# A change to a kernel

A Trainium2 kernel in Tile. Each change is traced through the code before it is run; then its result is given, and at the end why.

## The inputs

From the reference program:

~~~python
D_MODEL = 2048
BATCH = 1
SEQ = 256
DEPTH = 2
N_MIXERS = 2
N_SSD_LAYERS = (DEPTH + 1) // 2
N_DSA_LAYERS = DEPTH // 2
DN_ALPHA = (2.0 * DEPTH) ** 0.25
DN_BETA = (8.0 * DEPTH) ** -0.25
LN_EPS = 1e-5
RMS_EPS = 1e-6
SSD_EXPAND = 2
SSD_D_INNER = SSD_EXPAND * D_MODEL
SSD_HEAD_DIM = 64
SSD_N_HEADS = SSD_D_INNER // SSD_HEAD_DIM
SSD_N_GROUPS = 8
SSD_HEADS_PER_GROUP = SSD_N_HEADS // SSD_N_GROUPS
SSD_D_STATE = 128
SSD_D_CONV = 4
SSD_CHUNK = 256
SSD_CONV_DIM = SSD_D_INNER + 2 * SSD_N_GROUPS * SSD_D_STATE
SSD_IN_DIM = SSD_D_INNER + SSD_CONV_DIM + SSD_N_HEADS
SSD_NORM_GROUP = SSD_D_INNER // SSD_N_GROUPS
DSA_N_HEADS = 32
DSA_HEAD_DIM = 128
DSA_WIDTH = DSA_N_HEADS * DSA_HEAD_DIM
DSA_Q_RANK = 512
DSA_KV_RANK = 256
IDX_N_HEADS = 16
IDX_HEAD_DIM = 64
IDX_TOPK = 256
Q_BLOCK = 128
DSA_IN_DIM = DSA_Q_RANK + DSA_KV_RANK + IDX_HEAD_DIM + IDX_N_HEADS + DSA_WIDTH
kernel_name = 'hybrid_ssd_dsa_deepnorm'
~~~

The reference program's inputs, by name, type and shape:

~~~text
x: float32 [1, 256, 2048]
ssd_w_in: float32 [1, 2048, 10304]
ssd_conv_w: float32 [1, 4, 6144]
ssd_conv_b: float32 [1, 6144]
ssd_dt_bias: float32 [1, 64]
ssd_a_log: float32 [1, 64]
ssd_d_skip: float32 [1, 64]
ssd_norm_g: float32 [1, 4096]
ssd_w_out: float32 [1, 4096, 2048]
dsa_w_in: float32 [1, 2048, 4944]
dsa_q_norm_g: float32 [1, 512]
dsa_kv_norm_g: float32 [1, 256]
dsa_w_uq: float32 [1, 512, 4096]
dsa_w_uk: float32 [1, 32, 256, 128]
dsa_w_uv: float32 [1, 32, 256, 128]
dsa_w_idx_q: float32 [1, 512, 1024]
dsa_w_out: float32 [1, 4096, 2048]
ln_g: float32 [2, 2048]
ln_b: float32 [2, 2048]
~~~

## The kernel

This version passes the check below.

~~~python
import math
from contextlib import ExitStack
import concourse.bass as bass
import concourse.tile as tile
from concourse import mybir
from concourse.masks import make_identity
from concourse._compat import with_exitstack
F32 = mybir.dt.float32
F32R = mybir.dt.float32r
I32 = mybir.dt.int32
AF = mybir.ActivationFunctionType
ALU = mybir.AluOpType
PSUM = bass.MemoryType.PSUM
P = 128
T = 256
D = 2048
KT = D // P
NG = 8
NH1 = 64
NH2 = 32
NIX = 16
ALPHA = 4.0 ** 0.25
LN_EPS = 1e-5
RMS_EPS = 1e-6
ATT_SCALE = 128.0 ** -0.5
BIG = 1.5e38
GONE = -3.4e38
MAGIC = 1597463007.0
A2 = -(0.5 ** (1 / 3))
A1 = (-A2 / 2) ** (1 / 3)
A0 = -((A1 / 2) ** (1 / 3))
MAGIC1 = MAGIC + math.log2(-A0) * 2.0 ** 23 - 2.0 ** 31
PC_CONV = 0
PC_NORM = 240
PC_SKIP = 272
PC_LNG = 304
PC_LNB = 320
PC_QG = 336
PC_KVG = 340
PC_N = 342
RAW = 4
SPLIT = 4
DT_AT = 2
ON_ACT = 1
EARLY = 8
HELD = 6
LAST = 8
AHEAD = 4
class Unit:
    def __init__(self, src, width, pe):
        self.src, self.width, self.pe = src, width, pe
class Stream:
    def __init__(self, nc, wraw, whi, wlo):
        self.nc, self.wraw, self.whi, self.wlo = nc, wraw, whi, wlo
        self.units, self.starts, self.active = [], {}, []
        self.raws, self.parts, self.halfway = {}, {}, {}
        self.pos = self.ready = 0
        self.limit = 1 << 30
        self.homes = {}
    def add(self, src, width, pe):
        self.units.append(Unit(src, width, pe))
        return len(self.units) - 1
    def side(self, i, gen):
        self.starts.setdefault(i, []).append(gen)
    def load(self, i):
        if i < len(self.units):
            u = self.units[i]
            r = self.wraw.tile([P, 1024], F32, tag="raw", name=f"raw{i}")
            self.nc.sync.dma_start(r[:, :u.width], u.src)
            self.raws[i] = r
    def convert(self, i, eng, later=False):
        if i < len(self.units):
            w = self.units[i].width
            r = self.raws.pop(i)
            ph, pl = (self.homes[i],) * 2 if i in self.homes else (self.whi, self.wlo)
            h = ph.tile([P, 1024], F32R, tag="hi", name=f"hi{i}")
            l = pl.tile([P, 1024], F32R, tag="lo", name=f"lo{i}")
            self.nc.scalar.activation(h[:, :w], r[:, :w], AF.Copy)
            self.parts[i] = (h, l)
            self.halfway[i] = (l[:, :w], r[:, :w], h[:, :w].bitcast(F32))
        if not later:
            self.finish(i, eng)
    def finish(self, i, eng):
        if i in self.halfway:
            eng.tensor_sub(*self.halfway.pop(i))
        self.load(i + RAW)
    def start(self, i):
        assert i == self.ready
        self.convert(i, None, later=True)
        self.ready += 1
    def convert_to(self, end, eng=None):
        while self.ready < min(end, self.limit):
            self.convert(self.ready, eng or self.nc.vector)
            self.ready += 1
    def run(self, end):
        while self.pos < end:
            i = self.pos
            self.convert_to(i + SPLIT)
            self.units[i].pe(*self.parts.pop(i))
            self.active += [fn(*a) for fn, *a in self.starts.pop(i, [])]
            self.active = [g for g in self.active if next(g, self) is not self]
            self.pos += 1
    def drain(self):
        for g in self.active:
            for _ in g:
                pass
        self.active = []
@with_exitstack
def trunk_kernel(ctx: ExitStack, tc: tile.TileContext, x, xt, w1, wdt, dtp, prm, wo1,
                 wkv, wcq, wix, wg, wab, wo2, lnr, out):
    nc = tc.nc
    ctx.enter_context(tc.manual_schedule())
    cpool = ctx.enter_context(tc.tile_pool(name="cpool", bufs=1))
    big = ctx.enter_context(tc.tile_pool(name="big", bufs=1))
    wraw = ctx.enter_context(tc.tile_pool(name="wraw", bufs=RAW))
    whi = ctx.enter_context(tc.tile_pool(name="whi", bufs=SPLIT))
    wlo = ctx.enter_context(tc.tile_pool(name="wlo", bufs=SPLIT))
    dram = ctx.enter_context(tc.tile_pool(name="dram", bufs=1, space=bass.MemoryType.DRAM))
    p_acc = ctx.enter_context(tc.tile_pool(name="p_acc", bufs=3, space=PSUM))
    p_y = ctx.enter_context(tc.tile_pool(name="p_y", bufs=2, space=PSUM))
    p_m = ctx.enter_context(tc.tile_pool(name="p_m", bufs=2, space=PSUM))
    p_s = ctx.enter_context(tc.tile_pool(name="p_s", bufs=1, space=PSUM))
    st = Stream(nc, wraw, whi, wlo)
    v = nc.vector
    def acc_tile(name):
        return p_acc.tile([P, 512], F32, tag="acc", name=name)
    def y_tile(name):
        return p_y.tile([P, 512], F32, tag="y", name=name)
    def m_tile(name):
        return p_m.tile([P, 512], F32, tag="m", name=name)
    def s_tile(name):
        return p_s.tile([P, 512], F32, tag="s", name=name)
    xT = big.tile([P, KT, 2 * T], F32R, tag="A", name="xT")
    scr = big.tile([P, 8192], F32, tag="C", name="scr")
    xr = scr[:, 0:4096].rearrange("p (k t) -> p k t", k=KT)
    w_dt = scr[:, 4096:5120].rearrange("p (k c) -> p k c", k=KT)
    par = cpool.tile([P, PC_N], F32, tag="par", name="par")
    dtb = cpool.tile([NH1, 2], F32, tag="dtb", name="dtb")
    nc.gpsimd.dma_start(dtb, dtp)
    nc.gpsimd.dma_start(par, prm)
    ident = cpool.tile([P, P], F32, tag="ident", name="ident")
    make_identity(nc, ident)
    cmask = cpool.tile([P, 384], F32, tag="cmask", name="cmask")
    nc.gpsimd.memset(cmask, 1.0)
    for a, w in ((0, 256), (256, 128)):
        nc.gpsimd.affine_select(out=cmask[:, a:a + w], in_=cmask[:, a:a + w], pattern=[[1, w]],
                                compare_op=ALU.is_ge, fill=0.0, base=0, channel_multiplier=-1)
    sel = cpool.tile([P, 2, P], F32, tag="sel", name="sel")
    nc.gpsimd.memset(sel, 0.0)
    for k in range(2):
        nc.gpsimd.memset(sel[:, k, k:k + 1], 1.0 / 512.0)
    convh = cpool.tile([P, 240], F32, tag="convh", name="convh")
    yg = [big.tile([P, KT, 2 * T], F32R, tag="B", name="yg0"), None]
    def rsqrt(pool, dst, val, n, w, tag):
        t = pool.tile([n, w], F32, tag=tag, name=tag)
        v.tensor_scalar(dst.bitcast(I32), val.bitcast(I32), -0.5, MAGIC, op0=ALU.mult,
                        op1=ALU.add)
        for k in range(3):
            v.tensor_mul(t, dst, dst)
            v.scalar_tensor_tensor(t, t, -0.5, val, op0=ALU.mult, op1=ALU.mult)
            v.scalar_tensor_tensor(dst, t, 1.5, dst, op0=ALU.add, op1=ALU.mult)
    def rsqrt1_steps(dst, val, t):
        v.tensor_scalar(dst.bitcast(I32), val.bitcast(I32), -0.5, MAGIC1, op0=ALU.mult,
                        op1=ALU.add)
        for a in (A0, A1, A2):
            yield
            v.tensor_scalar(t, dst, dst, val, op0=ALU.mult, op1=ALU.mult)
            yield
            v.scalar_tensor_tensor(dst, t, -3.0 * a * a, dst, op0=ALU.add, op1=ALU.mult)
    def now(gen):
        for _ in gen:
            pass
    ssd = ExitStack()
    sp1 = ssd.enter_context(tc.tile_pool(name="sp1", bufs=1))
    sp2 = ssd.enter_context(tc.tile_pool(name="sp2", bufs=2))
    sp3 = ssd.enter_context(tc.tile_pool(name="sp3", bufs=3))
    acs_d = dram.tile([NH1, T], F32, tag="acs_d", name="acs_d")
    dtk = sp1.tile([P, 2, NH1], F32, tag="dtk", name="dtk")
    ask = sp1.tile([P, 2, NH1], F32, tag="ask", name="ask")
    p_dt = y_tile("p_dt")
    def small(k, n=T):
        return scr[0:NH1, 5120 + T * k:5120 + T * k + n]
    def dt_steps():
        x0, e, s, z, q, dtT, acs = (small(k) for k in range(7))
        an = small(7, 1)
        nc.scalar.activation(x0, p_dt[0:NH1, 0:T], AF.Identity, bias=dtb[:, 0:1])
        nc.scalar.activation(an, dtb[:, 1:2], AF.Exp)
        v.scalar_tensor_tensor(e, x0, -1.0, x0, op0=ALU.mult, op1=ALU.min)
        v.tensor_scalar_mul(an, an, -1.0)
        nc.scalar.activation(e, e, AF.Exp)
        v.tensor_scalar_add(s, e, 2.0)
        v.reciprocal(z, s)
        yield
        v.tensor_mul(s, e, z)
        v.tensor_mul(z, s, s)
        v.tensor_scalar_mul(q, z, 1.0 / 17.0)
        yield
        for c in (15, 13, 11, 9, 7, 5, 3):
            v.scalar_tensor_tensor(q, q, 1.0 / c, z, op0=ALU.add, op1=ALU.mult)
            if c in (11, 5):
                yield
        yield
        v.scalar_tensor_tensor(q, q, 1.0, s, op0=ALU.add, op1=ALU.mult)
        v.tensor_scalar_max(x0, x0, 0.0)
        v.scalar_tensor_tensor(dtT, q, 2.0, x0, op0=ALU.mult, op1=ALU.add)
        v.tensor_scalar_mul(x0, dtT, an)
        v.tensor_tensor_scan(acs, x0, x0, 0.0, ALU.add, ALU.bypass)
        nc.gpsimd.dma_start(acs_d, acs)
        yield
        yield
        pt = m_tile("p_dtt")
        for k, src in enumerate((dtT, acs)):
            for h in range(2):
                o = k * 128 + h * 64
                nc.tensor.transpose(pt[:, o:o + 64], src[:, h * P:(h + 1) * P],
                                    ident[0:NH1, 0:NH1])
        yield
        v.tensor_copy(dtk.rearrange("p a b -> p (a b)"), pt[:, 0:128])
        v.tensor_copy(ask.rearrange("p a b -> p (a b)"), pt[:, 128:256])
        yield
        yg[1] = big.tile([P, KT, 2 * T], F32R, tag="C", name="yg1")
        yield
    def stream_w(half, cell, name):
        def pe(h, l):
            if half == 0:
                cell["ps"] = acc_tile(name)
            ps, xs = cell["ps"], cell["x"][0]
            for k in range(8):
                kt = half * 8 + k
                nc.tensor.matmul(ps, h[:, k * P:(k + 1) * P], xs[:, kt, :], start=(kt == 0),
                                 stop=False, skip_group_check=True)
            for k in range(8):
                kt = half * 8 + k
                nc.tensor.matmul(ps[:, 0:T], l[:, k * P:(k + 1) * P], xs[:, kt, 0:T],
                                 start=False, stop=(kt == 15), skip_group_check=True)
        return pe
    def halves(dst, ps):
        nc.scalar.activation(dst, ps[:, T:2 * T], AF.Copy)
        yield
        v.tensor_add(dst, ps[:, 0:T], dst)
        yield
    G = [dict() for _ in range(NG)]
    MS = {}
    def conv_steps(g, kind, ci, cc, cell):
        ps = cell["ps"]
        acc = sp3.tile([P, T], F32, tag="cacc", name=f"ca{cc}")
        rw = sp3.tile([P, T], F32, tag="craw", name=f"cr{cc}")
        def w(k):
            return convh[:, cc * 5 + k:cc * 5 + k + 1]
        yield from halves(rw, ps)
        nc.scalar.activation(acc, rw, AF.Identity, scale=w(3), bias=w(4))
        yield
        for k in (2, 1, 0):
            d = 3 - k
            v.scalar_tensor_tensor(acc[:, d:], rw[:, :T - d], w(k), acc[:, d:],
                                   op0=ALU.mult, op1=ALU.add)
        yield
        nc.scalar.activation(rw, acc, AF.Tanh)
        yield
        if kind == "x":
            dst = sp2.tile([P, T], F32, tag="xs", name=f"xs{g}_{ci}", bufs=12)
        else:
            dst = sp1.tile([P, T], F32, tag=kind, name=f"{kind}{g}")
        v.scalar_tensor_tensor(dst, rw, 1.0, acc, op0=ALU.add, op1=ALU.mult)
        G[g][(kind, ci)] = dst
        yield
    def z_steps(g, ci, cell):
        ps = cell["ps"]
        zs = sp2.tile([P, T], F32, tag="zs", name=f"zs{g}_{ci}", bufs=4)
        yield from halves(zs, ps)
        th = sp3.tile([P, T], F32, tag="craw", name=f"zt{g}_{ci}")
        nc.scalar.activation(th, zs, AF.Tanh, scale=0.5)
        yield
        v.scalar_tensor_tensor(zs, th, 1.0, zs, op0=ALU.add, op1=ALU.mult)
        G[g][("z", ci)] = zs
        yield
    def cb_steps(g):
        pm = m_tile(f"cb{g}")
        b, c = G[g][("B", 0)], G[g][("C", 0)]
        nc.tensor.matmul(pm[:, 0:256], b[:, 0:P], c, start=True, stop=True)
        nc.tensor.matmul(pm[:, 256:384], b[:, P:T], c[:, P:T], start=True, stop=True)
        yield
        cm = sp2.tile([P, 384], F32, tag="cbm", name=f"cbm{g}")
        v.tensor_mul(cm, pm[:, 0:384], cmask)
        G[g]["cbm"] = cm
        yield
    def abc_steps(g, c):
        h = g * 8 + 2 * c
        a = sp3.tile([P, 2, T], F32, tag="abc", name=f"abc{h}")
        nc.gpsimd.dma_start(a, acs_d[h:h + 2, :].rearrange("(o h) t -> o h t", o=1)
                            .broadcast_to([P, 2, T]))
        G[g][("abc", c)] = a
        yield
    def m_steps(g, c):
        a = G[g].pop(("abc", c))
        es = []
        for k in range(2):
            hh = g * 8 + 2 * c + k
            e = sp3.tile([P, 384], F32, tag="E", name=f"E{hh}")
            for s, o in ((0, 0), (1, 256)):
                src, dst = a[:, k, s * P:T], e[:, o:o + T - s * P]
                if k < ON_ACT:
                    nc.scalar.activation(dst, src, AF.Relu, scale=-1.0, bias=ask[:, s, hh:hh + 1])
                else:
                    v.tensor_scalar(dst, src, ask[:, s, hh:hh + 1], 0.0,
                                    op0=ALU.subtract, op1=ALU.min)
            es.append(e)
        yield
        for k, e in enumerate(es):
            nc.scalar.activation(e, e, AF.Exp, scale=-1.0 if k < ON_ACT else 1.0)
        yield
        ms = []
        for k, e in enumerate(es):
            hh = g * 8 + 2 * c + k
            m = sp2.tile([P, 384], F32, tag="M", name=f"M{hh}", bufs=4)
            v.tensor_mul(m, e, G[g]["cbm"])
            ms.append(m)
        G[g][("M", c)] = ms
        yield
    def xst_steps(g, half):
        xsT = sp2.tile([P, 2, 2, P], F32, tag="xsT", name=f"xsT{g}_{half}")
        pm = m_tile(f"pxs{g}_{half}")
        for c in (0, 1):
            for s in (0, 1):
                o = (2 * s + c) * P
                nc.tensor.transpose(pm[:, o:o + P],
                                    G[g][("x", 2 * half + c)][:, s * P:(s + 1) * P], ident)
        yield
        h0 = g * 8 + 4 * half
        v.tensor_mul(xsT.rearrange("p s c (k q) -> p s (c k) q", k=2),
                     pm.rearrange("p (s h q) -> p s h q", s=2, h=4),
                     dtk[:, :, h0:h0 + 4].unsqueeze(3).broadcast_to([P, 2, 4, 64]))
        G[g][("xsT", half)] = xsT
        yield
    def y_steps(g, half):
        py = y_tile(f"y{g}_{half}")
        xsT = G[g][("xsT", half)]
        ms = [G[g].pop(("M", 2 * half + c)) for c in (0, 1)]
        for c in (0, 1):
            for s in (0, 1):
                ws = slice(s * 256, 256 + s * 128)
                for k in (0, 1):
                    ks = slice(64 * k, 64 * k + 64)
                    nc.tensor.matmul(py[ks, c * T + s * P:(c + 1) * T], xsT[:, s, c, ks],
                                     ms[c][k][:, ws], start=(c == 0 and s == 0),
                                     stop=(s == 1), skip_group_check=True)
        yield
        vts = [G[g][("x", 2 * half + c)] for c in (0, 1)]
        for c, vt in enumerate(vts):
            j = PC_SKIP + g * 4 + 2 * half + c
            v.scalar_tensor_tensor(vt, vt, par[:, j:j + 1], py[:, c * T:(c + 1) * T],
                                   op0=ALU.mult, op1=ALU.add)
            v.tensor_mul(vt, vt, G[g].pop(("z", 2 * half + c)))
        yield
        sqs = [sp2.tile([P, T], F32, tag="sq", name=f"sq{g}_{2 * half + c}", bufs=3)
               for c in (0, 1)]
        for vt, sq in zip(vts, sqs):
            nc.scalar.activation(sq, vt, AF.Square)
        yield
        if half == 0:
            nc.gpsimd.tensor_add(sqs[1], sqs[1], sqs[0])
            G[g]["sq"] = sqs[1]
            return
        for sq in sqs:
            nc.gpsimd.tensor_add(sq, sq, G[g].pop("sq"))
            G[g]["sq"] = sq
        yield
        yield
        yield
        b, k = divmod(g, 2)
        if k == 0:
            MS[b] = s_tile(f"ms{b}")
        nc.tensor.matmul(MS[b][:, 0:T], sel[:, k, :], sq, start=(k == 0), stop=(k == 1))
        yield
    def norm_steps(b):
        ms = sp1.tile([2, T], F32, tag="ms", name=f"msv{b}")
        nc.scalar.activation(ms, MS[b][0:2, 0:T], AF.Copy)
        md, rd = (dram.tile([2, T], F32, tag=t, name=f"{t}{b}") for t in ("ms_d", "rs_d"))
        nc.gpsimd.dma_start(md, ms)
        col = sp1.tile([P, 4], F32, tag="col", name=f"col{b}")
        rcl = sp1.tile([P, 4], F32, tag="rcl", name=f"rcl{b}")
        nc.gpsimd.dma_start(col, md.rearrange("g (q j) -> (g q) j", j=4))
        yield
        yield
        yield
        v.tensor_scalar_add(col, col, 4.0 * RMS_EPS)
        rsqrt(sp1, rcl, col, P, 4, "rq")
        nc.gpsimd.dma_start(rd.rearrange("g (q j) -> (g q) j", j=4), rcl)
        rb = sp1.tile([P, 2, T], F32, tag="rb", name=f"rbs{b}")
        nc.gpsimd.dma_start(rb, rd.rearrange("(o g) t -> o g t", o=1).broadcast_to([P, 2, T]))
        yield
        yield
        yield
        fts = {}
        for c in range(10):
            if c > 1:
                cc = 8 * b + c - 2
                dst = yg[cc // 16][:, cc % 16, :]
                v.tensor_sub(dst[:, T:2 * T], fts.pop(c - 2), dst[:, 0:T].bitcast(F32))
            if 0 < c < 9:
                cc = 8 * b + c - 1
                nc.scalar.activation(yg[cc // 16][:, cc % 16, 0:T], fts[c - 1], AF.Copy)
            if c < 8:
                g, cc = 2 * b + c // 4, 8 * b + c
                ft = fts[c] = sp3.tile([P, T], F32, tag="yf", name=f"yf{cc}")
                v.scalar_tensor_tensor(ft, G[g].pop(("x", c % 4)),
                                       par[:, PC_NORM + cc:PC_NORM + cc + 1],
                                       rb[:, c // 4, :], op0=ALU.mult, op1=ALU.mult)
            yield
            if b < 3:
                yield
    xcell = [xT]
    for g in range(NG):
        for kind, n in (("B", 1), ("C", 1), ("x", 4), ("z", 4)):
            for ci in range(n):
                cell = {"x": xcell}
                for half in range(2):
                    k = len(st.units)
                    i = st.add(w1[k], 1024, stream_w(half, cell, f"acc{k}"))
                if kind == "z":
                    st.side(i, (z_steps, g, ci, cell))
                else:
                    cc = {"x": g * 4 + ci, "B": 32 + g, "C": 40 + g}[kind]
                    st.side(i, (conv_steps, g, kind, ci, cc, cell))
    n_ssd = len(st.units)
    def out_proj(arr, act, name, evac, lead, tail, hold):
        cells = [{} for _ in range(4)]
        def mm(n, kb, h, l, half, part=None, cols=(0, 512), first=0):
            c0, c1 = cols
            ps = cells[n]["ps"][half][:, c0:c1] if part is None else part
            for k in range(2):
                kk = kb * 2 + k
                a = act[kk // 16][:, kk % 16, :]
                ah = a[:, half * P:(half + 1) * P]
                al = a[:, T + half * P:T + (half + 1) * P]
                hs, ls = h[:, k * 512 + c0:k * 512 + c1], l[:, k * 512 + c0:k * 512 + c1]
                nc.tensor.matmul(ps, ah, hs, start=(kk == 2 * first), stop=False)
                nc.tensor.matmul(ps, ah, ls, start=False, stop=False)
                nc.tensor.matmul(ps, al, hs, start=False, stop=(kk == 31))
        held = []
        def unit(n, kb):
            def pe(h, l):
                if kb == 0:
                    mk = (acc_tile, y_tile)[n % 2]
                    cells[n]["ps"] = [mk(f"{name}{n}_{j}") for j in range(2)]
                mm(n, kb, h, l, 0)
                if n == 3 and kb >= 16 - hold:
                    held.append((n, kb, h, l))
                    if kb == 15:
                        tail(cells[n], held, mm)
                else:
                    mm(n, kb, h, l, 1)
            i = st.add(arr[n * 16 + kb], 1024, pe)
            if kb == 15 and n < 3:
                for half in range(2):
                    st.side(i, (evac, n, half, cells[n]))
        for n in (0, 1):
            for kb in range(lead):
                unit(n, kb)
        for n in (0, 1):
            for kb in range(lead, 16):
                unit(n, kb)
        for n in (2, 3):
            for kb in range(16):
                unit(n, kb)
    L = {}
    def residual(n, half, cell):
        cs = slice(n * 512, (n + 1) * 512)
        rr = L["r"][:, half, cs]
        v.scalar_tensor_tensor(rr, L["x"][:, half, cs], ALPHA, cell["ps"][half],
                               op0=ALU.mult, op1=ALU.add)
        for k in range(2):
            v.bn_stats(L["st"][:, half, 2 * n + k, :], rr[:, k * T:(k + 1) * T])
        yield
    out_proj(wo1, yg, "o1_", residual, 12, lambda *a: L["tail1"](*a), HELD)
    n_o1 = len(st.units)
    st.limit = n_o1 + AHEAD
    st.side(DT_AT, (dt_steps,))
    for g in range(NG):
        u = 20 * g
        gap = 5 if g < 7 else 2
        st.side(u + 9, (cb_steps, g))
        st.side(u + 13, (xst_steps, g, 0))
        st.side(u + 18, (xst_steps, g, 1))
        for c in range(4):
            st.side(max(u + 5 + gap * c, 9 + c), (abc_steps, g, c))
            st.side(u + 13 + gap * c, (m_steps, g, c))
            if c % 2:
                st.side(u + 18 + max(gap * c, 2 * c), (y_steps, g, c // 2))
        if g % 2:
            st.side(u + 18 + gap * 3 + 7, (norm_steps, g // 2))
    def load_x(a, b):
        nc.sync.dma_start(xr[:, a:b, :], xt[:, a:b, :])
    def split_x(a, b):
        nc.scalar.activation(xT[:, a:b, 0:T], xr[:, a:b, :], AF.Copy)
        v.tensor_sub(xT[:, a:b, T:2 * T], xr[:, a:b, :], xT[:, a:b, 0:T].bitcast(F32))
    nc.sync.dma_start(w_dt, wdt)
    load_x(0, 2)
    load_x(2, 4)
    load_x(4, 8)
    load_x(8, 12)
    st.load(0)
    load_x(12, 16)
    for i in range(1, RAW):
        st.load(i)
    for kt in range(KT):
        nc.tensor.matmul(p_dt[0:NH1, 0:T], w_dt[:, kt, :], xr[:, kt, :],
                         start=(kt == 0), stop=(kt == KT - 1))
    split_x(0, 4)
    split_x(4, 8)
    split_x(8, 12)
    st.convert_to(1)
    split_x(12, 16)
    st.convert_to(2)
    v.tensor_scalar_mul(convh, par[:, PC_CONV:PC_CONV + 240], 0.5)
    st.run(n_ssd + 27)
    ssd.close()
    d1 = ctx.enter_context(tc.tile_pool(name="d1", bufs=1))
    between = ExitStack()
    wmore = between.enter_context(tc.tile_pool(name="wmore", bufs=6))
    for i in (-2, -1, 0, 1, 2, 3, 8, 9):
        st.homes[n_o1 + i] = wmore
    rx = big.tile([P, 4, D], F32, tag="A", name="rx")
    L["r"], L["x"] = rx[:, 0:2, :], rx[:, 2:4, :]
    x1f = [rx[:, 2 + k, 0:512].rearrange("p (j t) -> p j t", j=4) for k in range(2)]
    L["st"] = d1.tile([P, 2, 8, 6], F32, tag="st", name="st1")
    for n in range(2):
        cs = slice(n * 1024, (n + 1) * 1024)
        nc.gpsimd.dma_start(L["x"][:, :, cs], x[:, cs].rearrange("(h p) c -> p h c", p=P))
    x1_d = dram.tile([P, 2, D], F32, tag="x1_d", name="x1_d")
    def ln_stats(half):
        mv, rs, ve, t = (d1.tile([P, k], F32, tag=f"{t}{half}", name=f"{t}{half}")
                         for t, k in (("mv", 2), ("rs", 1), ("ve", 1), ("t", 1)))
        v.bn_aggr(mv, L["st"][:, half].rearrange("p a b -> p (a b)"))
        v.tensor_scalar_add(ve, mv[:, 1:2], LN_EPS)
        return mv, rs, rsqrt1_steps(rs, ve, t)
    X1 = []
    def stream_tok(kb, width, cell, name, held=None):
        def mm(kb, h, l, half):
            ps = cell["ps"][half][:, 0:width]
            for k in range(2):
                kt = kb * 2 + k
                ah = X1[0][:, kt, half * P:(half + 1) * P]
                al = X1[0][:, kt, T + half * P:T + (half + 1) * P]
                hs, ls = h[:, k * width:(k + 1) * width], l[:, k * width:(k + 1) * width]
                nc.tensor.matmul(ps, ah, hs, start=(kt == 0), stop=False)
                nc.tensor.matmul(ps, ah, ls, start=False, stop=False)
                nc.tensor.matmul(ps, al, hs, start=False, stop=(kt == 15))
        def pe(h, l):
            if kb == 0:
                cell["ps"] = [acc_tile(f"{name}{j}") for j in range(2)]
            mm(kb, h, l, 0)
            if held is None:
                mm(kb, h, l, 1)
                return
            held.append((kb, h, l))
            L["early"](kb)
            if len(held) == EARLY:
                for a in held:
                    mm(*a, 1)
                st.limit = 1 << 30
                st.convert_to(n_o1 + EARLY + 4)
        return pe
    GT = {}
    def gate_steps(h, cell):
        ps, d2 = cell["ps"], L["d2"]
        g = d2.tile([P, T], F32, tag="gate", name=f"gate{h}", bufs=12)
        yield from halves(g, ps)
        th = d2.tile([P, T], F32, tag="og", name=f"gth{h}", bufs=3)
        nc.scalar.activation(th, g, AF.Tanh, scale=0.5)
        yield
        v.scalar_tensor_tensor(g, th, 1.0, g, op0=ALU.add, op1=ALU.mult)
        GT[h] = g
        yield
    def add_gate(h):
        cell = {"x": xcell}
        for half in range(2):
            i = st.add(wg[h * 2 + half], 1024, stream_w(half, cell, f"g{h}"))
        st.side(i, (gate_steps, h, cell))
    A = {}
    def lat_norm(cell, width, g0, nt, name, dst):
        bs = d1.tile([P, 2, 6], F32, tag=name + "b", name=name + "b")
        mv = d1.tile([P, 2, 2], F32, tag=name + "m", name=name + "m")
        ss = d1.tile([P, 2], F32, tag=name + "s", name=name + "s")
        rs = d1.tile([P, 2], F32, tag=name + "r", name=name + "r")
        ps, tok = cell["ps"], A[name]
        for half in range(2):
            nc.scalar.activation(tok[:, half, :], ps[half][:, 0:tok.shape[2]], AF.Copy)
            v.bn_stats(bs[:, half], ps[half][:, 0:width])
        yield
        for half in range(2):
            v.bn_aggr(mv[:, half, :], bs[:, half])
        v.tensor_mul(ss, mv[:, :, 0], mv[:, :, 0])
        v.scalar_tensor_tensor(ss, ss, RMS_EPS, mv[:, :, 1], op0=ALU.add, op1=ALU.add)
        rsqrt(d1, rs, ss, P, 2, "sq")
        for half in range(2):
            v.tensor_scalar_mul(tok[:, half, 0:width], tok[:, half, 0:width], rs[:, half:half + 1])
        yield
        yield
        for q in range(nt // 2):
            pm = m_tile(f"{name}t{q}")
            for k in range(2):
                for half in range(2):
                    o = k * T + half * P
                    c = (2 * q + k) * P
                    nc.tensor.transpose(pm[:, o:o + P], tok[:, half, c:c + P], ident)
            yield
            for k in range(2):
                kt = 2 * q + k
                gs = par[:, g0 + kt:g0 + kt + 1]
                hi, lo = A[dst][:, kt, 0:T], A[dst][:, kt, T:2 * T]
                nc.scalar.activation(hi, pm[:, k * T:(k + 1) * T], AF.Copy, scale=gs)
                v.scalar_tensor_tensor(lo, pm[:, k * T:(k + 1) * T], gs, hi.bitcast(F32),
                                       op0=ALU.mult, op1=ALU.subtract)
            yield
    def kidx_steps(cell):
        yield
        tok, kd = A["kv"], A["kd"]
        v.tensor_scalar_mul(A["wi"], tok[:, :, 320:336], 0.25 * 0.125)
        for k in range(2):
            v.tensor_copy(kd[:, :, k * 64:(k + 1) * 64], tok[:, :, 256:320])
        yield
        yield
        pm = m_tile("kdt")
        for half in range(2):
            nc.tensor.transpose(pm[:, half * P:(half + 1) * P], kd[:, half, :], ident)
        yield
        v.tensor_copy(A["kp"], pm[:, 0:T])
        yield
    cells = {"kv": {}, "q": {}}
    held = []
    for kb in range(8):
        i = st.add(wcq[kb], 1024, stream_tok(kb, 512, cells["q"], "qp",
                                             held if kb < EARLY else None))
    st.side(i, (lat_norm, cells["q"], 512, PC_QG, 4, "q", "cqT"))
    for kb in range(8):
        i = st.add(wkv[kb], 672, stream_tok(kb, 336, cells["kv"], "kvp"))
    st.side(i, (lat_norm, cells["kv"], 256, PC_KVG, 2, "kv", "ckvT"))
    st.side(i, (kidx_steps, cells["kv"]))
    gates = iter(range(NH2))
    for _ in range(3):
        add_gate(next(gates))
    def idx_pe(q, cell):
        def pe(h, l):
            cell["ps"] = acc_tile(f"ix{q}")
            for k in range(2):
                ps = cell["ps"][:, k * T:(k + 1) * T]
                for kt in range(4):
                    o = (k * 4 + kt) * P
                    nc.tensor.matmul(ps, h[:, o:o + P], cqT[:, kt, 0:T], start=(kt == 0), stop=False)
                    nc.tensor.matmul(ps, h[:, o:o + P], cqT[:, kt, T:2 * T], start=False, stop=False)
                    nc.tensor.matmul(ps, l[:, o:o + P], cqT[:, kt, 0:T], start=False, stop=(kt == 3))
        return pe
    def idx_steps(q, cell):
        qx = A["qx"][:, q]
        nc.scalar.activation(qx.rearrange("p a b -> p (a b)"), cell["ps"], AF.Copy)
        yield
        yield
        kp = A["kp"]
        wi = A["wi"]
        sc = A["sc"]
        for k in range(2):
            c = 2 * q + k
            pj = y_tile(f"sa{c}"), m_tile(f"sb{c}")
            for a, w, b, n in ((P, T, 0, T), (0, P, T, P)):
                for j in range(2):
                    js = slice(64 * j, 64 * j + 64)
                    nc.tensor.matmul(pj[j][:, b:b + n], qx[js, k, a:w], kp[js, 0:n],
                                     start=True, stop=True, skip_group_check=True)
            yield
            for j in range(2):
                r = A["ra"][:, k, j * 384:(j + 1) * 384]
                nc.scalar.activation(r, pj[j][:, 0:384], AF.Relu)
            for j in range(2):
                r = A["ra"][:, k, j * 384:(j + 1) * 384]
                hd = 2 * c + j
                for a, b, n, h in ((128, 0, 256, 1), (0, 256, 128, 0)):
                    v.scalar_tensor_tensor(sc[:, a:a + n], r[:, b:b + n], wi[:, h, hd:hd + 1],
                                           sc[:, a:a + n], op0=ALU.mult, op1=ALU.add)
        yield
    def top_steps():
        sc = A["sc"]
        for k in range(8):
            for j, (a, b) in enumerate(((0, 128), (128, 384))):
                m8 = d2.tile([P, 8], F32, tag=f"m8{j}", name=f"m8_{k}_{j}")
                v.max(m8, sc[:, a:b])
                v.match_replace(sc[:, a:b], m8, sc[:, a:b], GONE)
            yield
        v.tensor_scalar(mb, sc, -3.2e38, -BIG, op0=ALU.is_gt, op1=ALU.mult)
        v.tensor_add(mb, mb, A["cb"])
        yield
    for q in range(4):
        cell = {}
        i = st.add(wix[q], 1024, idx_pe(q, cell))
        st.side(i, (idx_steps, q, cell))
    st.side(i + 5, (top_steps,))
    for _ in range(5):
        add_gate(next(gates))
    PR = {}
    def pair_a(p):
        def pe(h, l):
            pk, pv = acc_tile(f"k{p}"), acc_tile(f"v{p}")
            for k in range(2):
                ps = pk[:, k * T:(k + 1) * T]
                for ct in range(2):
                    o = ct * 256 + k * P
                    nc.tensor.matmul(ps, h[:, o:o + P], ckvT[:, ct, 0:T], start=(ct == 0), stop=False)
                    nc.tensor.matmul(ps, h[:, o:o + P], ckvT[:, ct, T:2 * T], start=False, stop=False)
                    nc.tensor.matmul(ps, l[:, o:o + P], ckvT[:, ct, 0:T], start=False, stop=(ct == 1))
            for s in range(2):
                ps = pv[:, s * T:(s + 1) * T]
                for ct in range(2):
                    o = 512 + ct * 256
                    ch = ckvT[:, ct, s * P:(s + 1) * P]
                    cl = ckvT[:, ct, T + s * P:T + (s + 1) * P]
                    nc.tensor.matmul(ps, ch, h[:, o:o + T], start=(ct == 0), stop=False)
                    nc.tensor.matmul(ps, ch, l[:, o:o + T], start=False, stop=False)
                    nc.tensor.matmul(ps, cl, h[:, o:o + T], start=False, stop=(ct == 1))
            PR[p] = {"pk": pk, "pv": pv}
        return pe
    def pair_b(p):
        def pe(h, l):
            pq = acc_tile(f"q{p}")
            for k in range(2):
                ps = pq[:, k * T:(k + 1) * T]
                for kt in range(4):
                    o = (k * 4 + kt) * P
                    nc.tensor.matmul(ps, h[:, o:o + P], cqT[:, kt, 0:T], start=(kt == 0), stop=False)
                    nc.tensor.matmul(ps, h[:, o:o + P], cqT[:, kt, T:2 * T], start=False, stop=False)
                    nc.tensor.matmul(ps, l[:, o:o + P], cqT[:, kt, 0:T], start=False, stop=(kt == 3))
            PR[p]["pq"] = pq
        return pe
    def evac_steps(p, names):
        for nm in names:
            t = d2.tile([P, 2, T], F32, tag="h" + nm, name=f"h{nm}{p}", bufs=3)
            nc.scalar.activation(t.rearrange("p a b -> p (a b)"), PR[p]["p" + nm], AF.Copy)
            PR[p][nm] = t
        yield
    def head_steps(h):
        p, k = divmod(h, 2)
        qT, kT, vv = PR[p]["q"][:, k, :], PR[p]["k"][:, k, :], PR[p]["v"]
        pl = y_tile(f"lg{h}")
        nc.tensor.matmul(pl[:, 0:128], qT[:, 0:P], kT[:, 0:P], start=True, stop=True)
        nc.tensor.matmul(pl[:, 128:384], qT[:, P:T], kT, start=True, stop=True)
        yield
        lg = d2.tile([P, 384], F32, tag="lg", name=f"lgs{h}")
        mx = d2.tile([P, 2], F32, tag="mx", name=f"mx{h}")
        sm = d2.tile([P, 2], F32, tag="sm", name=f"sm{h}")
        rn = d2.tile([P, 2], F32, tag="rn", name=f"rn{h}")
        parts = ((0, 0, 128), (1, 128, 384))
        for j, a, b in parts:
            v.tensor_tensor_reduce(out=lg[:, a:b], in0=pl[:, a:b], in1=mb[:, a:b],
                                   scale=-ATT_SCALE, scalar=3.0e38, op0=ALU.add, op1=ALU.min,
                                   accum_out=mx[:, j:j + 1])
        yield
        for j, a, b in parts:
            nc.scalar.activation(lg[:, a:b], lg[:, a:b], AF.Exp, scale=-1.0,
                                 bias=mx[:, j:j + 1], accum_out=sm[:, j:j + 1])
        yield
        v.reciprocal(rn, sm)
        for j, a, b in parts:
            v.tensor_scalar(lg[:, a:b], lg[:, a:b], rn[:, j:j + 1], 0.5,
                            op0=ALU.mult, op1=ALU.mult)
        yield
        yield
        pt = m_tile(f"pt{h}")
        for a in (0, 128, 256):
            nc.tensor.transpose(pt[:, a:a + 128], lg[:, a:a + 128], ident)
        yield
        prT = d2.tile([P, 384], F32, tag="prT", name=f"prT{h}")
        nc.scalar.activation(prT, pt[:, 0:384], AF.Copy)
        yield
        yield
        po = y_tile(f"o{h}")
        nc.tensor.matmul(po[:, 0:T], vv[:, 0, k * P:(k + 1) * P], prT[:, 0:256],
                         start=True, stop=False)
        nc.tensor.matmul(po[:, P:T], vv[:, 1, k * P:(k + 1) * P], prT[:, 256:384],
                         start=False, stop=True)
        yield
        og = d2.tile([P, T], F32, tag="og", name=f"og{h}", bufs=3)
        v.tensor_mul(og, po[:, 0:T], GT.pop(h))
        if h == 0:
            OG.append(big.tile([P, KT, 2 * T], F32R, tag="A", name="og0"))
        if h == 16:
            OG.append(big.tile([P, KT, 2 * T], F32R, tag="C", name="og1"))
        dst = OG[h // 16][:, h % 16, :]
        yield
        nc.scalar.activation(dst[:, 0:T], og, AF.Copy)
        yield
        v.tensor_sub(dst[:, T:2 * T], og, dst[:, 0:T].bitcast(F32))
        yield
    OG = []
    left = NH2 - 8
    for p in range(NH2 // 2):
        src = wab[2 * p]
        i = st.add(wab[2 * p], 1024, pair_a(p))
        st.side(i, (evac_steps, p, ("k", "v")))
        i = st.add(wab[2 * p + 1], 1024, pair_b(p))
        st.side(i, (evac_steps, p, ("q",)))
        st.side(i + 2, (head_steps, 2 * p))
        st.side(i + 5, (head_steps, 2 * p + 1))
        n = (left * (p + 1)) // 16 - (left * p) // 16
        for _ in range(n):
            add_gate(next(gates))
    n_heads = len(st.units)
    def residual2(n, half, cell):
        cs = slice(n * 512, (n + 1) * 512)
        rr = L["r"][:, half, cs]
        v.scalar_tensor_tensor(rr, rr, ALPHA, cell["ps"][half], op0=ALU.mult, op1=ALU.add)
        for k in range(2):
            v.bn_stats(L["st"][:, half, 2 * n + k, :], rr[:, k * T:(k + 1) * T])
        yield
    out_proj(wo2, OG, "o2_", residual2, 13, lambda *a: L["tail2"](*a), LAST)
    pts = {}
    def normed(half, between=()):
        mv, rs, steps = ln_stats(half)
        for step in between:
            next(step, None)
            next(steps, None)
        now(steps)
        for step in between:
            now(step)
        if half == 0:
            for n in range(4):
                s = L["r"][:, half, n * 512:(n + 1) * 512]
                v.tensor_scalar(s, s, mv[:, 0:1], rs, op0=ALU.subtract, op1=ALU.mult)
            return
        nm = d1.tile([P, 1], F32, tag="nm", name="nm")
        v.scalar_tensor_tensor(nm, mv[:, 0:1], -1.0, rs, op0=ALU.mult, op1=ALU.mult)
        for n in range(4):
            s = L["r"][:, half, n * 512:(n + 1) * 512]
            if n % 2:
                nc.scalar.activation(s, s, AF.Identity, scale=rs, bias=nm)
            else:
                v.tensor_scalar(s, s, mv[:, 0:1], rs, op0=ALU.subtract, op1=ALU.mult)
    def turn(half, q):
        pts[half, q] = pm = (m_tile, m_tile, s_tile, y_tile)[q](f"x1t{half}{q}")
        for j in range(4):
            kt = 4 * q + j
            nc.tensor.transpose(pm[:, j * P:(j + 1) * P], L["r"][:, half, kt * P:(kt + 1) * P],
                                ident)
    def put(half, q):
        t = x1f[q % 2]
        for j in range(4):
            kt = 4 * q + j
            gs, bs = (par[:, c + kt:c + kt + 1] for c in (PC_LNG, PC_LNB))
            nc.scalar.activation(t[:, j, :], pts[half, q][:, j * P:(j + 1) * P], AF.Identity,
                                 scale=gs, bias=bs)
        hi, lo = (X1[0][:, 4 * q:4 * q + 4, o + half * P:o + (half + 1) * P] for o in (0, T))
        if q < 2:
            v.tensor_copy(hi, t)
        else:
            nc.scalar.activation(hi, t, AF.Copy)
        yield
        v.tensor_sub(lo, t, hi.bitcast(F32))
    def tail1(cell, held, mm):
        now(residual(3, 0, cell))
        normed(0)
        X1.append(big.tile([P, KT, 2 * T], F32R, tag="B", name="x1T"))
        xcell[0] = X1[0]
        for a in held[:4]:
            mm(*a, 1)
        turn(0, 0)
        turn(0, 1)
        mm(*held[4], 1)
        turn(0, 2)
        turn(0, 3)
        mm(*held[5], 1)
        st.limit = n_o1 + EARLY + 2
        st.convert_to(n_o1 + AHEAD)
        now(put(0, 0))
        now(put(0, 1))
        st.convert_to(n_o1 + AHEAD + 1)
        now(residual(3, 1, cell))
        st.convert_to(n_o1 + 6)
        p2, p3 = put(0, 2), put(0, 3)
        def split():
            st.start(n_o1 + 6)
            st.start(n_o1 + 7)
            yield
            st.finish(n_o1 + 6, v)
        normed(1, (p2, p2, p3, p3, split()))
        st.finish(n_o1 + 7, v)
    def early(kb):
        if kb == 6:
            turn(1, 0)
            turn(1, 1)
            now(put(1, 0))
            now(put(1, 1))
        elif kb == 7:
            turn(1, 2)
            turn(1, 3)
            now(put(1, 2))
            now(put(1, 3))
            st.convert_to(n_o1 + EARLY + 2)
    L.update(tail1=tail1, early=early)
    st.run(n_o1)
    st.drain()
    sC = big.tile([P, 8192], F32, tag="C", name="sC")
    o = [0]
    def area(*shape):
        n = math.prod(shape)
        t = sC[:, o[0]:o[0] + n]
        o[0] += n
        if len(shape) == 2:
            t = t.rearrange("p (a b) -> p a b", a=shape[0])
        elif len(shape) == 3:
            t = t.rearrange("p (a b c) -> p a b c", a=shape[0], b=shape[1])
        return t
    A.update(kv=area(2, 336), q=area(2, 512), wi=area(2, NIX), kd=area(2, P),
             kp=area(T), qx=area(4, 2, T), ra=area(2, 768), sc=area(384),
             cb=area(384))
    nc.gpsimd.memset(A["cb"], 0.0)
    for a, w, b in ((0, 128, 0), (128, 256, 128)):
        nc.gpsimd.affine_select(out=A["cb"][:, a:a + w], in_=A["cb"][:, a:a + w],
                                pattern=[[-1, w]], compare_op=ALU.is_ge, fill=-BIG, base=b,
                                channel_multiplier=1)
    nc.gpsimd.tensor_copy(A["sc"], A["cb"])
    st.run(n_o1 + EARLY)
    nc.gpsimd.dma_start(x1_d, L["r"])
    st.run(n_o1 + EARLY + 2)
    between.close()
    lat = ctx.enter_context(tc.tile_pool(name="lat", bufs=1))
    ckvT = lat.tile([P, 2, 2 * T], F32R, tag="ckvT", name="ckvT")
    cqT = lat.tile([P, 4, 2 * T], F32R, tag="cqT", name="cqT")
    A.update(ckvT=ckvT, cqT=cqT)
    mb = lat.tile([P, 384], F32, tag="mb", name="mb")
    heads = ExitStack()
    d2 = L["d2"] = heads.enter_context(tc.tile_pool(name="d2", bufs=2))
    def x1_steps():
        for n in range(4):
            cs = slice(n * 512, (n + 1) * 512)
            gb = [d2.tile([P, 512], F32, tag=t, name=f"gb{n}_{t}", bufs=3) for t in ("hk", "hq")]
            for k in range(2):
                nc.gpsimd.dma_start(gb[k], lnr[k:k + 1, cs].broadcast_to([P, 512]))
            yield
            for op, w in ((v.tensor_mul, gb[0]), (v.tensor_add, gb[1])):
                for half in range(2):
                    r = L["r"][:, half, cs]
                    yield
                    op(r, r, w)
    def last(cell, held, mm):
        r, sts = L["r"], L["st"]
        def mean(half):
            mv, rs, ve, t = (d1.tile([P, k], F32, tag=f"{a}{half}", name=f"{a}{half}")
                             for a, k in (("mv", 2), ("rs", 1), ("ve", 1), ("t", 1)))
            v.bn_aggr(mv, sts[:, half].rearrange("p a b -> p (a b)"))
            v.tensor_scalar_add(ve, mv[:, 1:2], LN_EPS)
            return mv, rs, rsqrt1_steps(rs, ve, t)
        def cut(half, n):
            cs = slice(n * 512, (n + 1) * 512)
            return r[:, half, cs], gbf[:, 0, cs], gbf[:, 1, cs]
        def center(half, n, mv):
            s, g, _ = cut(half, n)
            v.scalar_tensor_tensor(s, s, mv[:, 0:1], g, op0=ALU.subtract, op1=ALU.mult)
        def scale(half, n, rs):
            s, _, b = cut(half, n)
            v.scalar_tensor_tensor(s, s, rs, b, op0=ALU.mult, op1=ALU.add)
            cs = slice(n * 512, (n + 1) * 512)
            nc.sync.dma_start(out[half * P:(half + 1) * P, cs], s)
        def normed2(half):
            mv, rs, steps = mean(half)
            for n in range(4):
                next(steps, None)
                next(steps, None)
                center(half, n, mv)
            now(steps)
            for n in range(4):
                scale(half, n, rs)
        part = m_tile("part")
        k = len(held) - 4
        for a in held[:k]:
            mm(*a, 1)
        for a in held[k:]:
            mm(*a, 1, cols=(0, 256))
        for a in held[k:]:
            mm(*a, 1, part=part[:, 0:256], cols=(256, 512), first=held[k][1])
        c3 = r[:, 1, 1536:2048]
        now(residual2(3, 0, cell))
        normed2(0)
        v.scalar_tensor_tensor(c3, c3, ALPHA, cell["ps"][1], op0=ALU.mult, op1=ALU.add)
        v.bn_stats(sts[:, 1, 6, :], c3[:, 0:256])
        v.tensor_add(c3[:, 256:512], c3[:, 256:512], part[:, 0:256])
        v.bn_stats(sts[:, 1, 7, :], c3[:, 256:512])
        normed2(1)
    L["tail2"] = last
    st.run(n_heads)
    fin = big.tile([P, 4, D], F32, tag="B", name="fin")
    L["r"], gbf = fin[:, 0:2, :], fin[:, 2:4, :]
    nc.gpsimd.dma_start(fin[:, 0:2, :], x1_d)
    st.side(n_heads + 7, (x1_steps,))
    nc.gpsimd.dma_start(gbf, lnr[2:4, :].rearrange("(o h) t -> o h t", o=1).broadcast_to([P, 2, D]))
    st.run(n_heads + 40)
    heads.close()
    wmore = ctx.enter_context(tc.tile_pool(name="wlast", bufs=4))
    for i in range(len(st.units) - 4, len(st.units)):
        st.homes[i] = wmore
    st.run(len(st.units))
    st.drain()
def _arrays(i):
    import numpy as np
    def blocks(w, cols):
        k, n = w.shape
        w = w.reshape(k // 256, 2, P, n // cols, cols).transpose(3, 0, 2, 1, 4)
        return w.reshape(-1, P, 2 * cols)
    def columns(w):
        n = w.shape[1]
        return w.reshape(2, 8, P, n // P, P).transpose(3, 0, 2, 1, 4).reshape(-1, P, 1024)
    def chan(a):
        a = a.reshape((-1, P) + a.shape[1:])
        return np.swapaxes(a, 0, 1).reshape(P, -1)
    x = i["x"].reshape(T, D)
    w_in = i["ssd_w_in"][0]
    z, xs, bc = w_in[:, :4096], w_in[:, 4096:8192], w_in[:, 8192:10240]
    order = []
    for g in range(NG):
        order += [bc[:, g * P:(g + 1) * P], bc[:, 1024 + g * P:1024 + (g + 1) * P],
                  xs[:, g * 512:(g + 1) * 512], z[:, g * 512:(g + 1) * 512]]
    conv = np.concatenate([i["ssd_conv_w"][0].T, i["ssd_conv_b"][0][:, None]], 1)
    prm = np.concatenate([
        chan(conv), chan(i["ssd_norm_g"][0]), chan(np.repeat(i["ssd_d_skip"][0], 64)),
        chan(i["ln_g"][0]), chan(i["ln_b"][0]), chan(i["dsa_q_norm_g"][0]),
        chan(i["dsa_kv_norm_g"][0])], 1)
    d_in = i["dsa_w_in"][0]
    def pairs(w, nk):
        return w.reshape(nk, P, 16, 256).transpose(2, 1, 0, 3)
    uk, uv = (i[n][0].transpose(1, 0, 2).reshape(256, 4096) for n in ("dsa_w_uk", "dsa_w_uv"))
    wa = np.concatenate([pairs(uk, 2).reshape(16, P, 512), pairs(uv, 2).reshape(16, P, 512)], 2)
    wb = i["dsa_w_uq"][0].reshape(4, P, 16, 2, P).transpose(2, 1, 3, 0, 4).reshape(16, P, 1024)
    wix = i["dsa_w_idx_q"][0].reshape(4, P, 4, 2, P).transpose(2, 1, 3, 0, 4).reshape(4, P, 1024)
    return {
        "x": x,
        "xt": x.T.reshape(KT, P, T).transpose(1, 0, 2),
        "w1": columns(np.concatenate(order, 1)),
        "wdt": w_in[:, 10240:].reshape(KT, P, NH1).transpose(1, 0, 2),
        "dtp": np.stack([i["ssd_dt_bias"][0], i["ssd_a_log"][0]], 1),
        "prm": prm,
        "wo1": blocks(i["ssd_w_out"][0], 512),
        "wkv": blocks(d_in[:, 512:848], 336),
        "wcq": blocks(d_in[:, :512], 512),
        "wix": wix,
        "wg": columns(d_in[:, 848:]),
        "wab": np.stack([wa, wb], 1).reshape(32, P, 1024),
        "wo2": blocks(i["dsa_w_out"][0], 512),
        "lnr": np.concatenate([i["ln_g"][0:1], i["ln_b"][0:1], i["ln_g"][1:2], i["ln_b"][1:2]], 0),
    }
def kernel(**inputs):
    import numpy as _np
    import concourse.bacc as _bacc
    import concourse.tile as _tile
    from concourse import mybir as _mybir
    from concourse.bass_utils import run_bass_kernel_spmd as _run
    nc = _bacc.Bacc("TRN2", target_bir_lowering=False, num_devices=1)
    arrays, args = {}, []
    for name, a in _arrays({k: _np.asarray(a) for k, a in inputs.items()}).items():
        a = _np.ascontiguousarray(a)
        arrays[f"in_{name}_dram"] = a
        args.append(nc.dram_tensor(f"in_{name}_dram", a.shape, _mybir.dt.from_np(a.dtype), kind="ExternalInput").ap())
    args.append(nc.dram_tensor("out_0_dram", (T, D), _mybir.dt.float32, kind="ExternalOutput").ap())
    with _tile.TileContext(nc) as tc:
        trunk_kernel(tc, *args)
    r = _run(nc, [arrays], core_ids=[0])
    return r.results[0]["out_0_dram"].reshape(1, T, D)
~~~

## The check

Each version is built for the chip and then run in the instruction-level simulator with its race detector on. The run must end, and the outputs must be finite and agree with the reference within bounds. A version can fail by a data race, a semaphore race, a deadlock, NaN or inf, wrong values, a read of memory that it has not written, or a refusal by the build. The simulator fills memory that was never written with NaN and refuses most reads of bytes that still belong to an earlier tile. Tile gives a tile its slot at its first write; tiles of one tag take their slots in the order in which the code first writes them, while other ready work may be reordered; a deadlock over slots is found when the kernel is built. The race detector takes semaphore waits and drains, with what follows from them, as order. Queue order serves between TensorE's matmuls and transposes, except in the row-tile case below; on another engine it does not order a compute instruction's write after an earlier compute instruction's read, whatever the distance. It also counts as data races, when nothing orders them, two engines on one PSUM bank and 32-partition quadrant, reads included; two matmuls from different row tiles of one tiling mode into one bank and quadrant; and two Pool instructions in which different Q7 cores both read or both write the same 16 partitions, the cores being counted from each operand's start partition. A wait on an engine's compute instruction covers its earlier compute instructions. Most reads of SBUF or PSUM bytes last written under another tensor's name are refused, padding included.

## Change 1, to the kernel above

~~~diff
--- before.py
+++ after.py
@@ -286,7 +286,7 @@
         yield
     def abc_steps(g, c):
         h = g * 8 + 2 * c
-        a = sp3.tile([P, 2, T], F32, tag="abc", name=f"abc{h}")
+        a = sp3.tile([P, 2, T], F32, tag="abc", name=f"abc{h}", bufs=2)
         nc.gpsimd.dma_start(a, acs_d[h:h + 2, :].rearrange("(o h) t -> o h t", o=1)
                             .broadcast_to([P, 2, T]))
         G[g][("abc", c)] = a
@@ -296,7 +296,7 @@
         es = []
         for k in range(2):
             hh = g * 8 + 2 * c + k
-            e = sp3.tile([P, 384], F32, tag="E", name=f"E{hh}")
+            e = sp2.tile([P, 384], F32, tag="M", name=f"M{hh}", bufs=8)
             for s, o in ((0, 0), (1, 256)):
                 src, dst = a[:, k, s * P:T], e[:, o:o + T - s * P]
                 if k < ON_ACT:
@@ -309,13 +309,9 @@
         for k, e in enumerate(es):
             nc.scalar.activation(e, e, AF.Exp, scale=-1.0 if k < ON_ACT else 1.0)
         yield
-        ms = []
-        for k, e in enumerate(es):
-            hh = g * 8 + 2 * c + k
-            m = sp2.tile([P, 384], F32, tag="M", name=f"M{hh}", bufs=4)
-            v.tensor_mul(m, e, G[g]["cbm"])
-            ms.append(m)
-        G[g][("M", c)] = ms
+        for e in es:
+            v.tensor_mul(e, e, G[g]["cbm"])
+        G[g][("M", c)] = es
         yield
     def xst_steps(g, half):
         xsT = sp2.tile([P, 2, 2, P], F32, tag="xsT", name=f"xsT{g}_{half}")
@@ -332,45 +328,41 @@
                      dtk[:, :, h0:h0 + 4].unsqueeze(3).broadcast_to([P, 2, 4, 64]))
         G[g][("xsT", half)] = xsT
         yield
-    def y_steps(g, half):
-        py = y_tile(f"y{g}_{half}")
-        xsT = G[g][("xsT", half)]
-        ms = [G[g].pop(("M", 2 * half + c)) for c in (0, 1)]
-        for c in (0, 1):
+    def y_steps(g):
+        pys = [y_tile(f"y{g}_{half}") for half in range(2)]
+        for c in range(4):
+            py, o = pys[c // 2], (c % 2) * T
+            xsT, m = G[g][("xsT", c // 2)], G[g].pop(("M", c))
             for s in (0, 1):
                 ws = slice(s * 256, 256 + s * 128)
                 for k in (0, 1):
                     ks = slice(64 * k, 64 * k + 64)
-                    nc.tensor.matmul(py[ks, c * T + s * P:(c + 1) * T], xsT[:, s, c, ks],
-                                     ms[c][k][:, ws], start=(c == 0 and s == 0),
+                    nc.tensor.matmul(py[ks, o + s * P:o + T], xsT[:, s, c % 2, ks],
+                                     m[k][:, ws], start=(c % 2 == 0 and s == 0),
                                      stop=(s == 1), skip_group_check=True)
         yield
-        vts = [G[g][("x", 2 * half + c)] for c in (0, 1)]
-        for c, vt in enumerate(vts):
-            j = PC_SKIP + g * 4 + 2 * half + c
-            v.scalar_tensor_tensor(vt, vt, par[:, j:j + 1], py[:, c * T:(c + 1) * T],
-                                   op0=ALU.mult, op1=ALU.add)
-            v.tensor_mul(vt, vt, G[g].pop(("z", 2 * half + c)))
-        yield
-        sqs = [sp2.tile([P, T], F32, tag="sq", name=f"sq{g}_{2 * half + c}", bufs=3)
-               for c in (0, 1)]
-        for vt, sq in zip(vts, sqs):
-            nc.scalar.activation(sq, vt, AF.Square)
-        yield
-        if half == 0:
-            nc.gpsimd.tensor_add(sqs[1], sqs[1], sqs[0])
-            G[g]["sq"] = sqs[1]
-            return
-        for sq in sqs:
-            nc.gpsimd.tensor_add(sq, sq, G[g].pop("sq"))
-            G[g]["sq"] = sq
+        total = None
+        for half in range(2):
+            vts = [G[g][("x", 2 * half + c)] for c in (0, 1)]
+            for c, vt in enumerate(vts):
+                j = PC_SKIP + g * 4 + 2 * half + c
+                v.scalar_tensor_tensor(vt, vt, par[:, j:j + 1],
+                                       pys[half][:, c * T:(c + 1) * T], op0=ALU.mult, op1=ALU.add)
+                v.tensor_mul(vt, vt, G[g].pop(("z", 2 * half + c)))
+            yield
+            for c, vt in enumerate(vts):
+                sq = sp2.tile([P, T], F32, tag="sq", name=f"sq{g}_{2 * half + c}", bufs=3)
+                nc.scalar.activation(sq, vt, AF.Square)
+                if total is not None:
+                    nc.gpsimd.tensor_add(sq, sq, total)
+                total = sq
         yield
         yield
         yield
         b, k = divmod(g, 2)
         if k == 0:
             MS[b] = s_tile(f"ms{b}")
-        nc.tensor.matmul(MS[b][:, 0:T], sel[:, k, :], sq, start=(k == 0), stop=(k == 1))
+        nc.tensor.matmul(MS[b][:, 0:T], sel[:, k, :], total, start=(k == 0), stop=(k == 1))
         yield
     def norm_steps(b):
         ms = sp1.tile([2, T], F32, tag="ms", name=f"msv{b}")
@@ -485,10 +477,9 @@
         for c in range(4):
             st.side(max(u + 5 + gap * c, 9 + c), (abc_steps, g, c))
             st.side(u + 13 + gap * c, (m_steps, g, c))
-            if c % 2:
-                st.side(u + 18 + max(gap * c, 2 * c), (y_steps, g, c // 2))
+        st.side(u + 16 + gap * 3, (y_steps, g))
         if g % 2:
-            st.side(u + 18 + gap * 3 + 7, (norm_steps, g // 2))
+            st.side(u + 18 + gap * 3 + 5, (norm_steps, g // 2))
     def load_x(a, b):
         nc.sync.dma_start(xr[:, a:b, :], xt[:, a:b, :])
     def split_x(a, b):
~~~

### Trace

1. Hunks in order.
   - `abc_steps`: tag `abc` goes from 3 slots to 2.
   - `m_steps`: tag `E` (3 slots) disappears. `e` becomes a tile of tag `M` with 8 slots (previously 4).
   - `m_steps` tail: the mask multiply is done in place, and `G[g][("M", c)]` holds `es`.
   - `y_steps`: one generator per group. It takes two `y` PSUM tiles at once, with `sq` (3 slots) written one at a time and summed on Pool into `total`.
   - Side schedule: `y_steps` starts at `u + 16 + gap*3`, `norm_steps` at `u + 18 + gap*3 + 5`.

2. Space. Removing `E` frees 3 × 1536 = 4608 bytes and the third `abc` slot frees 2048. Tag `M` adds 4 × 1536 = 6144. The total falls by 512 bytes per partition.

3. Is every `M` ready when `y_steps` pops it? With gap 5, `m_steps` c=3 starts at u+28. Its Relu is at u+28, Exp at u+29, and the multiply plus `G` entry at u+30; `y_steps` starts at u+31. For g=7 (u=140, gap 2), c=3 runs at 159, 160, 161 and `y_steps` starts at 162. `xst_steps` half 1 sets `xsT` at u+19. All names exist.

4. `M` slots. Tile 8g+2c+k reuses the slot of the same c in group g-1, last read by the matmuls of `y_steps` at (u-20)+31 = u+11. The first new write is at u+13. For g=7 the figures are 151 and 153. Order holds.

5. `xsT` has two slots: half 0 is written at u+14 and half 1 at u+19, after the matmuls at u+11. `zs` has four: ci=0 is first written at u+13, and its predecessor is last read at u+12; ci=2 is at u+17 against u+13. `xs` has twelve: ci is written at u+10+2ci, while the norm of group g-3 reads it no later than u+4+2ci. These close on the counts.

6. PSUM. Both `y` tiles of group g start at u+31, and the previous pair was read by `scalar_tensor_tensor` at u+12 and u+13. For g=7 the reads end at 164, and `out_proj` n=1 asks for two `y` tiles only at unit 172. The start flag `c % 2 == 0 and s == 0` clears each tile's two quadrant pairs once, as before. Operands span all 128 rows, so only column tiles differ. No bank is shared by two live tiles.

7. Does `MS` precede `norm_steps`? From t0 the steps are matmuls, half 0, half 0 squares with half 1, half 1 squares, two empty steps, and then the `MS` matmul at t0+6. That is u+37, against norm at u+38. For g=7 it is 168 against 169. The last norm writes column 9 at 169+15 = 184, before `st.run(n_ssd + 27)` ends with unit 186. The `out_proj` unit for kb=12 is 184, and its columns 24 and 25 are written by 178.

8. `abc` with two slots. For gap 5, DMAs start at u+5 (9 for g=0), 10, 15, 20 and reads at u+13, 18, 23, 28; c=2 at u+15 follows the read at u+13, and c=3 at u+20 follows u+18. For g=7 the DMAs come at 145, 147, 149, 151 and the reads at 153, 155, 157, 159. The c=1 DMA at 147 needs the g=6 c=3 read at 148. The c=2 DMA at 149 needs the c=0 reads at 153. The c=3 DMA at 151 needs the c=1 reads at 155. The old three slots also had c=3 at 151 waiting on 153. A DMA coded before its release is therefore not fatal by itself; the question is what sits behind it on Pool.

9. What Pool work follows the c=3 DMA in code? `y_steps` of g=6 (u=120) starts at 151. At 153 it writes squares 24 and 25 on ScalarE and issues `nc.gpsimd.tensor_add(sq, sq, total)`, which reads 24 and writes 25. That add is coded after the c=3 DMA on Pool. The wait of a DMA is taken by its issuing sequencer, since the Trainium skill states that DMA engines do not wait on semaphores. So if Pool keeps code order, the add stands behind the DMA.

10. What needs that add? At 154 `y_steps` g=6 writes squares 26 and 27. With three slots, 26 takes 23's slot, freed by the g=5 `MS` matmul at 137. Square 27 takes 24's slot, which is freed only by the add of step 9. So the ScalarE Square of 27 waits for Pool.

11. What does the c=3 DMA need? It needs the release of the c=1 `abc` tile. One of that tile's readers is `nc.scalar.activation(dst, src, AF.Relu, ...)` of `m_steps` c=1, at 155, coded on ScalarE after the Square of 27. The Trainium skill states that ScalarE is strict FIFO. The c=0 case is not stuck: its Relu at 153 follows only squares 24 and 25, whose slots (21 and 22) are free, so the c=2 DMA goes out.

12. The ring is: c=3 `abc` DMA → c=1 Relu → (ScalarE order) Square 27 → slot of square 24 → Pool add → (Pool order) c=3 `abc` DMA. In the earlier version, `y_steps` half 0 of g=6 ran at 143 with its add at 146, before the Pool block. Half 1 started at 153 with squares at 155, after the c=0 Relu at 153 that the three-slot DMA awaited. That version had no ring.

13. Could the order be broken by the builder? The ring uses two engine orders and disappears if the ready add is placed ahead of the blocked DMA. The kernel enters `tc.manual_schedule()`, whose definition is not printed. The hand-timed generators read as code order being kept on each engine. This is the uncertain link.

14. Weighing. Values, space, PSUM and names close, and no unordered access was found. The one fault is the g=7 burst at gap 2 with two `abc` slots, combined with squares whose Pool adds now fall between its DMAs and its reads. With engine code order kept, the build is expected to find the slot cycle. If ready work on Pool may overtake, the version would pass. The forecast is a deadlock.

Verdict before the run: it deadlocks (chance of passing: 34 in 100).

### Result

The version deadlocked.

~~~text
DeadlockException: Deadlock detected!
Tile sq6_3_5304 (needed by I-5305, InstActivation from kernel.py::355) is waiting for a slot of tag 'sq' of pool 'sp2' (bufs=3); all of that tag's slots are held by sq6_0_5246, sq6_1_5248, sq6_2_5301.
Tile abc62_5183 (needed by I-5184, InstDMACopy from kernel.py::290) is waiting for a slot of tag 'abc' of pool 'sp3' (bufs=2); all of that tag's slots are held by abc58_5026, abc60_5099.
Tile raw162_5315 (needed by I-5316, InstDMACopy from kernel.py::69) is waiting for a slot of tag 'raw' of pool 'wraw' (bufs=4); all of that tag's slots are held by raw158_5142, raw159_5189, raw160_5226, raw161_5273.
If the tiles on a line above must be live at the same time, raise bufs= for their tag or give some of them another tag.
  line 1051, in kernel: with _tile.TileContext(nc) as tc:
~~~

## Trying a fix

Steps 9 to 12 found this ring. `sq6_3` waits while `sq6_0`, `sq6_1` and `sq6_2` hold the three `sq` slots; `abc62`, the c=3 tile of g=7, waits while `abc58` and `abc60` hold both `abc` slots. A repair has to code that DMA after the Pool adds and its release.

~~~diff
--- before.py
+++ after.py
@@ -476,5 +476,6 @@
         st.side(u + 18, (xst_steps, g, 1))
         for c in range(4):
-            st.side(max(u + 5 + gap * c, 9 + c), (abc_steps, g, c))
+            lead = 10 if g == 7 and c > 1 else 5
+            st.side(max(u + lead + gap * c, 9 + c), (abc_steps, g, c))
             st.side(u + 13 + gap * c, (m_steps, g, c))
         st.side(u + 16 + gap * 3, (y_steps, g))
~~~

For g=7 the c=2 and c=3 DMAs move from 149 and 151 to 154 and 156, after the slot-releasing reads at 153 and 155 and before their own reads at 157 and 159. The g=6 adds at 153 and 154 then precede both on Pool, so Square 27 gets its slot. The c=1 DMA at 147 still precedes its release at 148, with no add between. Space is unchanged. A second fault hidden by the first is the remaining risk. Chance of passing: 88 in 100.

The patched version passed the check.

The run confirms that no slot cycle is left and that the rest of the change holds in the check; the patched version was not run on a chip. The patch cures the fault. It gives up distance between DMA and read: three units instead of eight for c=2 and c=3 of g=7. By step 11 the c=2 DMA was not stuck; moving c=3 alone was not tested. By the counts, a fourth `sq` slot would also open the ring, for 1024 bytes per partition, untried; so the sentence before the patch, that a repair has to code that DMA later, is too strict.

## Why change 1 failed

The deciding rule is that Tile keeps code order on an engine here, so a slot may not wait on work that itself depends on something coded behind the waiter on the waiter's engine. The code's order and the deadlock show this. Before the change, the third `abc` slot made the c=3 DMA wait only for the c=0 reads at 153, and g=6's half-0 add stood at 146.

On a chip. The build stops while the instructions are being ordered, so no program exists and nothing reaches a chip.

The trace in hindsight. The forecast was right, by the right cause. Steps 8 to 12 decided it, and they hold. Step 13 rested on `tc.manual_schedule()`, which is not printed; the result settles that the blocked DMA on Pool was not overtaken by the ready add. The patched version passed, so the check found no second fault behind the first.

To carry over. When a tag's slots are cut, or its consumers are moved later, list per engine in code order each first write beside the read that frees its slot. Where a write is coded before that read, check what is queued behind it and whether the read depends on any of it, above all in a tail with a shorter gap.
